# A change to a kernel

A Trainium2 kernel in raw Bass. Each change is traced through the code before it is run; then its result is given, and at the end why.

## The inputs

From the reference program:

~~~python
D_MODEL = 1024
BATCH = 1
SEQ = 1024
DEPTH = 1
DEC_BATCH = 8
DEC_SEQ = 1
PAST_LEN = 256
PAGE_SIZE = 128
HEAD_DIM = 64
DIL_PAIRS = ((128, 1), (512, 4), (2048, 16))
N_DIL = 3
H_G = D_MODEL // 256
N_A_HEADS = N_DIL * H_G
H_B = D_MODEL // 128
A_W = N_A_HEADS * HEAD_DIM
B_W = H_B * HEAD_DIM
N_IN = 3 * A_W + 3 * B_W + 2 * D_MODEL
BLK = 128
Q_BLK = 128
ALIBI_MAX = 8.0
SB_BIAS_INIT = -6.0
N_GROUPS = 4
E_PER = 8
N_EXPERTS = N_GROUPS * E_PER
TOP_K = 2
D_EXPERT = D_MODEL // 2
PLE_DIM = 256
EPS = 1e-6
kernel_name = 'dilated_stickbreak_hmoe_decoder_step'
_drawn_inputs = setup_inputs
def setup_inputs(seed: int = 0) -> dict:
    key = jax.random.key(seed)
    ks = iter(jax.random.split(key, 40))
    nrm = lambda shape, scale: jax.random.normal(next(ks), shape, jnp.float32) * scale
    gain = lambda shape: 1.0 + nrm(shape, 0.02)
    n_pages = PAST_LEN // PAGE_SIZE
    used = DEC_BATCH * n_pages
    n_pool = used + max(1, used // 4)
    page_table = jax.random.permutation(next(ks), n_pool)[:used].reshape(DEC_BATCH, n_pages).astype(jnp.int32)
    return {
        'x_prompt': nrm((BATCH, SEQ, D_MODEL), 1.0),
        'x_sample': nrm((DEC_BATCH, DEC_SEQ, D_MODEL), 1.0),
        'cache_win1': nrm((DEPTH, DEC_BATCH, min(DIL_PAIRS[0][0], PAST_LEN), 2, H_G, HEAD_DIM), 1.0),
        'cache_win2': nrm((DEPTH, DEC_BATCH, min(DIL_PAIRS[1][0], PAST_LEN), 2, H_G, HEAD_DIM), 1.0),
        'cache_win3': nrm((DEPTH, DEC_BATCH, min(DIL_PAIRS[2][0], PAST_LEN), 2, H_G, HEAD_DIM), 1.0),
        'cache_sb': nrm((DEPTH, n_pool, PAGE_SIZE, 2, H_B, HEAD_DIM), 1.0),
        'page_table': page_table,
        'p_prompt': nrm((DEPTH, BATCH, SEQ, PLE_DIM), 1.0),
        'p_sample': nrm((DEPTH, DEC_BATCH, DEC_SEQ, PLE_DIM), 1.0),
        'g_mix': gain((DEPTH, D_MODEL)),
        'w_in': nrm((DEPTH, D_MODEL, N_IN), D_MODEL ** -0.5),
        'w_oa': nrm((DEPTH, H_G * HEAD_DIM, D_MODEL), (H_G * HEAD_DIM) ** -0.5),
        'w_ob': nrm((DEPTH, B_W, D_MODEL), B_W ** -0.5),
        'b_sb': SB_BIAS_INIT + nrm((DEPTH, H_B), 0.5),
        'w_out': nrm((DEPTH, D_MODEL, D_MODEL), D_MODEL ** -0.5),
        'g_moe': gain((DEPTH, D_MODEL)),
        'w_rg': nrm((DEPTH, D_MODEL, N_GROUPS), D_MODEL ** -0.5),
        'b_rg': nrm((DEPTH, N_GROUPS), 0.01),
        'w_re': nrm((DEPTH, D_MODEL, N_GROUPS * E_PER), D_MODEL ** -0.5),
        'b_re': nrm((DEPTH, N_GROUPS * E_PER), 0.01),
        'w_up': nrm((DEPTH, N_EXPERTS, D_MODEL, D_EXPERT), D_MODEL ** -0.5),
        'w_gate': nrm((DEPTH, N_EXPERTS, D_MODEL, D_EXPERT), D_MODEL ** -0.5),
        'w_down': nrm((DEPTH, N_EXPERTS, D_EXPERT, D_MODEL), D_EXPERT ** -0.5),
        'g_ple': gain((DEPTH, D_MODEL)),
        'w_pg': nrm((DEPTH, D_MODEL, D_MODEL), D_MODEL ** -0.5),
        'w_pp': nrm((DEPTH, PLE_DIM, D_MODEL), PLE_DIM ** -0.5),
        'g_final': gain((D_MODEL,)),
    }
def setup_inputs(seed=0):
    import zlib
    import numpy as np
    out = dict(_drawn_inputs(seed))
    spreads = {}
    factors = {'g_mix': 2.838,
     'b_sb': 2.972,
     'b_rg': 24.183,
     'b_re': 13.815,
     'g_ple': 59.159,
     'g_final': 7.838,
     'cache_sb': 8.0,
     'g_moe': 3.97}
    for name, (base, spread) in spreads.items():
        noise = np.random.default_rng([zlib.crc32(name.encode()), seed]).standard_normal(out[name].shape)
        drawn = base * np.exp(spread * noise) if base else spread * noise
        out[name] = __import__('jax').numpy.asarray(drawn.astype(out[name].dtype))
    for name, factor in factors.items():
        out[name] = (out[name] * factor).astype(out[name].dtype)
    return out
~~~

## The kernel

This version passes the check below. Parts that the changes do not touch are left out, as marked.

~~~python
from contextlib import ExitStack
import concourse.bass as bass
from concourse import mybir
F32 = mybir.dt.float32
F32R = mybir.dt.float32r
I32 = mybir.dt.int32
ALU = mybir.AluOpType
ACT = mybir.ActivationFunctionType
AX = mybir.AxisListType.X
P = 128
D = 1024
KD = D // P
SEQ = 1024
# ... lines 14 to 16 left out
TT = QT + 1
# ... lines 18 to 34 left out
KF = FE // P
# ... lines 36 to 41 left out
NB = MAXBLK + MAXBLK % 2
# ... lines 43 to 47 left out
def need(eng, sem, value):
    if not isinstance(value, int) or value > 0:
        eng.wait_ge(sem, value)
# ... lines 51 to 62 left out
def rows(t):
    return P if t < QT else DEC
def products(pe, out, w_high, w_low, m_high, m_low, first, last):
    pe.matmul(out, w_low, m_high, start=first, stop=False)
    pe.matmul(out, w_high, m_low, start=False, stop=False)
    return pe.matmul(out, w_high, m_high, start=False, stop=last)
def norm_in(nc, g, x_of):
    ctx = ExitStack()
    with ctx:
        sb = lambda n, s, d=F32: ctx.enter_context(nc.sbuf_tensor(n, s, d))
        sem = lambda n: ctx.enter_context(nc.semaphore(n))
# ... lines 74 to 76 left out
        sq = sb("n_sq", [P, D])
# ... lines 78 to 81 left out
        tp = [ctx.enter_context(nc.psum_tensor(f"n_tp{j}", [P, KD, P], F32)) for j in range(2)]
        x_in = [sem(f"n_x_in{j}") for j in range(R)]
        gm_in, ssq, mean, root, inv, scaled, turned, stored = map(sem, (
# ... lines 85 to 95 left out
        def _(act):
            for t in range(TT):
# ... lines 98 to 101 left out
                act.activation(sq[0:r, :], xt[0:r, t % R, :], ACT.Square,
                               accum_out=ss[0:r, t:t + 1]).then_inc(ssq, 1)
# ... lines 104 to 187 left out
def project(nc, g):
    ctx = ExitStack()
    with ctx:
        sb = lambda n, s, d=F32: ctx.enter_context(nc.sbuf_tensor(n, s, d))
        sem = lambda n: ctx.enter_context(nc.semaphore(n))
# ... lines 193 to 200 left out
        tp = [ctx.enter_context(nc.psum_tensor(f"p_tp{j}", [P, 4, P], F32)) for j in range(2)]
# ... lines 202 to 205 left out
        acc_full, zc_full, tail_full, tail_read, tp_full, zk_full, wh_full, wl_full, uh_full, ul_full = map(sem, (
# ... lines 207 to 210 left out
        u, uh, ul, ident, zT, ztok = g["u"], g["uh"], g["ul"], g["ident"], g["zT"], g["ztok"]
# ... lines 212 to 270 left out
        def _(pe):
            def turn(it, b, kept):
                pe.wait_ge(zc_full, it * 2 * NSPLIT + (b + 1) * NSPLIT)
                for n, (t0, m) in enumerate(GROUPS if kept else ()):
                    need(pe, zk_full, it * 4 + (2 * b + n - 1 - 4 * QUERIES))
                    for t in range(t0, t0 + m):
                        last = pe.transpose(tp[n][:, t - t0, :], zc[:, b, t * P:(t + 1) * P], ident[:, :])
                    last.then_inc(tp_full, 1)
                need(pe, tail_read, it * 2 + (b - 1))
                if not (final(it) and b == 1):
                    pe.wait_ge(zc_full, it * 2 * NSPLIT + (b + 1) * NSPLIT + 1)
                pe.transpose(tail[b], zc[:, b, SEQ:NT], ident[:, :]).then_inc(tail_full, 1)
# ... lines 283 to 394 left out
def stick_and_gates(nc, g, c0):
    ctx = ExitStack()
    with ctx:
        sb = lambda n, s, d=F32: ctx.enter_context(nc.sbuf_tensor(n, s, d))
        sem = lambda n: ctx.enter_context(nc.semaphore(n))
        ps = lambda n, s: ctx.enter_context(nc.psum_tensor(n, s, F32))
        ORDER = (7, 0, 6, 1, 5, 2, 4, 3)
        PAIRS = H_B // 2
# ... lines 403 to 422 left out
        gate = g["spare"]
        S = ps("s_S", [P, 2, HALF])
        tp = [ps(f"s_tp{j}", [P, 512]) for j in range(2)]
# ... lines 426 to 431 left out
        tp_full, tp_read, o_full, o_read = map(sem, ("s_tp_full", "s_tp_read", "s_o_full", "s_o_read"))
# ... lines 433 to 435 left out
        gwh_full, gwl_full, acc_full, gate_full = map(sem, ("s_wh_full", "s_wl_full", "s_acc_full", "s_gate_full"))
        ident, zT, ztok, obT, uh, ul, gT = (g[n] for n in ("ident", "zT", "ztok", "obT", "uh", "ul", "gT"))
# ... lines 438 to 447 left out
        for st in range(STEPS):
# ... lines 449 to 500 left out
        def _(pe):
# ... lines 502 to 511 left out
            def turn(u):
                pe.wait_ge(al_full, u + 1)
                for n, (t0, m) in enumerate(turn_groups(unit(u)[2] + 1)):
                    need(pe, tp_read, first[u] + n - 1)
                    for t in range(m):
                        last = pe.transpose(tp[(first[u] + n) % 2][:, t * P:(t + 1) * P],
                                            z[:, u % ZB, (t0 + t) * P:(t0 + t + 1) * P], ident[:, :])
                    last.then_inc(tp_full, 1)
# ... lines 520 to 655 left out
def dilated(nc, g):
    ctx = ExitStack()
    with ctx:
        sb = lambda n, s, d=F32: ctx.enter_context(nc.sbuf_tensor("d_" + n, s, d))
        sem = lambda n: ctx.enter_context(nc.semaphore("d_" + n))
        ps = lambda n, s: ctx.enter_context(nc.psum_tensor("d_" + n, s, F32))
        PAIRS = H_G // 2
# ... lines 663 to 727 left out
        inv = sb("inv", [P, PAIRS, SEQ])
# ... lines 729 to 740 left out
        tp = [ps(f"tp{b}", [P, 512]) for b in range(2)]
# ... lines 742 to 748 left out
        s_full, row_full, joint_step, nm_full, p_full, tp_full, o_full, oa_read, ob_read, fin = map(sem, (
# ... lines 750 to 754 left out
        wo_in, y_out = ([sem(f"{n}{b}") for b in range(2)] for n in ("wo_in", "y_out"))
# ... lines 756 to 763 left out
        ident, zT, ztok, oaT, obT, ybT = g["ident"], g["zT"], g["ztok"], g["oaT"], g["obT"], g["ybT"]
# ... lines 765 to 852 left out
        def _(pe):
# ... lines 854 to 867 left out
            def turn(a):
                p_, u = place(a)
                for b in range(2):
                    pe.wait_ge(p_full, 2 * a + b + 1)
                    need(pe, pT_full[b], a)
                    for t in range(width(u) // P):
                        c = START[u] + t * P
                        last = pe.transpose(tp[b][:, t * P:(t + 1) * P], row[:, b, c:c + P], ident[:, :])
                    last.then_inc(tp_full, 1)
# ... lines 877 to 958 left out
        def _(act):
# ... lines 960 to 990 left out
            for s in range(LAST):
# ... lines 992 to 1004 left out
                if s in at_exp:
# ... lines 1006 to 1008 left out
                    for b in range(2):
                        r = row[:, b, START[u]:START[u + 1]]
                        act.activation(r, r, ACT.Exp, scale=SCALE, bias=one(nm, p_, b, u),
                                       accum_out=one(den, p_, b, u)).then_inc(p_full, 1)
# ... lines 1013 to 1015 left out
        def _(dve):
# ... lines 1017 to 1033 left out
            for s in range(LAST):
# ... lines 1035 to 1057 left out
                if s in at_score:
                    a = at_score[s]
                    p_, u = place(a)
                    for b in range(2):
# ... lines 1062 to 1073 left out
                        dve.tensor_tensor_reduce(out=dst, in0=table, in1=src, scale=1.0, scalar=NEG, op0=ALU.add,
                                                 op1=ALU.max, accum_out=one(mst, p_, b, u)).then_inc(row_full, 1)
# ... lines 1076 to 1079 left out
                if s in at_sum:
                    p_ = at_sum[s]
                    dve.wait_ge(sum_full, p_ + 1)
                    dve.tensor_tensor(total[:, p_, :, :], den[:, p_, 0, :, :], sum_ps, ALU.add).then_inc(total_step, 1)
# ... lines 1084 to 1089 left out
                if s in at_done:
# ... lines 1091 to 1093 left out
                    dve.tensor_tensor(oaT[:, p_, 0:SEQ], acc[:, p_, :], inv[:, p_, :], ALU.mult).then_inc(fin, 1)
def decode_and_gates(nc, g, chunks):
    ctx = ExitStack()
    with ctx:
        sb = lambda n, s, d=F32: ctx.enter_context(nc.sbuf_tensor(n, s, d))
        sem = lambda n: ctx.enter_context(nc.semaphore(n))
        ps = lambda n, s: ctx.enter_context(nc.psum_tensor(n, s, F32))
# ... lines 1101 to 1126 left out
        gate = g["spare"]
        small = g["spare_small"]
        st = small[0:BHD, 0:2 * P].rearrange("p (x n) -> p x n", x=2)
# ... lines 1130 to 1162 left out
        gwh_full, gwl_full, acc_full, gate_full = map(sem, ("g_wh_full", "g_wl_full", "g_acc_full", "g_gate_full"))
        ident, ztok, oaT, obT, uh, ul, gT = (g[n] for n in ("ident", "ztok", "oaT", "obT", "uh", "ul", "gT"))
# ... lines 1165 to 1243 left out
        def _(dve):
# ... lines 1245 to 1253 left out
            def dilated_scores(x):
# ... lines 1255 to 1257 left out
                dve.tensor_reduce(s[:, x, :], K[:, x, :, :].rearrange("p b (h d) -> p (b h) d", d=HD), AX,
                                  ALU.add).then_inc(scored, 1)
# ... lines 1260 to 1286 left out
            def stick_scores(b):
# ... lines 1288 to 1293 left out
                for x in range(PG):
                    dve.tensor_reduce(es[:, x, b, :], PK[:, b, x, :].rearrange("p (h d) -> p h d", d=HD), AX,
                                      ALU.add).then_inc(es_full, 1)
# ... lines 1297 to 1332 left out
        def _(act):
# ... lines 1334 to 1342 left out
            def evict(grp):
# ... lines 1344 to 1350 left out
                act.activation(gate[:, c % 2, x * NS:(x + 1) * NS], acc[grp % 3][:, 0:NS], ACT.Copy).then_inc(gate_full, 1)
                if x == NSPLIT - 1:
                    act.wait_ge(gate_full, grp + 1)
                    act.dma_start(gT[c, :, :], gate[:, c % 2, :]).then_inc(g_out[c % 2], 16)
# ... lines 1355 to 1361 left out
            for n in range(STEPS):
# ... lines 1363 to 1368 left out
                if n == S_SCORES_T:
# ... lines 1370 to 1374 left out
                    act.activation(ew, ew, ACT.Exp, scale=-1.0).then_inc(t_full, 1)
# ... lines 1376 to 1461 left out
def merge_and_residual(nc, g, x_of):
    ctx = ExitStack()
    with ctx:
        sb = lambda n, s, d=F32: ctx.enter_context(nc.sbuf_tensor(n, s, d))
        sem = lambda n: ctx.enter_context(nc.semaphore(n))
        ps = lambda n, s: ctx.enter_context(nc.psum_tensor(n, s, F32))
# ... lines 1468 to 1490 left out
        OA, SPARE = CB * NT, (CB + 2) * NT
        sq = flat2[:, OA:OA + D]
# ... lines 1493 to 1498 left out
        st = sb("r_st", [P, 3, TT])
        acc = [ps(f"r_acc{j}", [P, D]) for j in range(2)]
        tp = ps("r_tp", [P, KD // 2, P])
# ... lines 1502 to 1507 left out
        oh_full, ol_full, woh_full, wol_full, sig_full, full, pa_full, pb_full, summed, mh_full, ml_full = map(sem, (
            "m_oh_full", "m_ol_full", "m_wh_full", "m_wl_full", "m_sig_full", "m_full", "m_pa_full", "m_pb_full", "m_summed",
            "m_mh_full", "m_ml_full"))
        wh_full, wl_full, small_in, acc_full, h_full, ssq, mean, root, inv, u2_full, tp_full, u2T_full, lg_full, lg_read, cleared = \
# ... lines 1512 to 1514 left out
        logit, oaT, gT, ybT, ident = g["logit"], g["oaT"], g["gT"], g["ybT"], g["ident"]
# ... lines 1516 to 1530 left out
        def _(sp):
# ... lines 1532 to 1539 left out
            def load_x(t):
# ... lines 1541 to 1543 left out
                sp.dma_start(xt[t % XT][0:rows(t), :], x_of(t)).then_inc(x_in[t % XT], 16)
# ... lines 1545 to 1574 left out
        def _(pe):
            def group(j):
# ... lines 1577 to 1581 left out
                for i in range(q):
                    cols = slice((c + i) * P, (c + i + 1) * P)
# ... lines 1584 to 1587 left out
            def turn(v, half):
                r = rows(v)
                if half == 0:
                    pe.wait_ge(u2_full, v + 1)
                need(pe, u2T_full, 2 * v + half)
                for k in range(KD // 2):
                    at = (half * KD // 2 + k) * P
                    last = pe.transpose(tp[:, k, 0:r], u2[0:r, v % 2, at:at + P], ident[0:r, 0:r])
                last.then_inc(tp_full, 1)
# ... lines 1597 to 1607 left out
            for t in range(TT):
# ... lines 1609 to 1611 left out
                for k in range(KD):
                    if t == 0:
                        pe.wait_ge(wl_full, k + 1)
                    for c in range(2):
                        cols = slice(c * 512, (c + 1) * 512)
# ... lines 1617 to 1633 left out
        def _(act):
            def opened(j):
# ... lines 1636 to 1638 left out
                act.activation(two, two, ACT.Sigmoid).then_inc(sig_full, 1)
# ... lines 1640 to 1648 left out
            def square(t):
                r = rows(t)
                act.wait_ge(h_full, t + 1)
                act.activation(sq[0:r, :], xt[t % XT][0:r, :], ACT.Square, accum_out=st[0:r, 0, t:t + 1]).then_inc(ssq, 1)
                act.dma_start(g["h_kept"][t * P:t * P + r, :], xt[t % XT][0:r, :]).then_inc(h_out[t % XT], 16)
            def norm_root(t):
                r = rows(t)
                act.wait_ge(mean, t + 1)
                act.activation(st[0:r, 1, t:t + 1], st[0:r, 1, t:t + 1], ACT.Sqrt).then_inc(root, 1)
# ... lines 1658 to 1692 left out
        def _(dve):
            def gated(j):
                _, _, q, _, n = GROUPS[j]
                dve.wait_ge(sig_full, j + 1)
                dve.tensor_tensor(part(j, 1), part(j, 1), part(j, 2), ALU.mult).then_inc(pb_full, 1)
                dve.wait_ge(full, j + 1)
                dve.tensor_tensor(part(j, 0), part(j, 0), bank[j % 2][:, 0:q * n], ALU.mult).then_inc(pa_full, 1)
                dve.wait_ge(pa_full, j + 1)
                dve.wait_ge(pb_full, j + 1)
                dve.tensor_tensor(part(j, 2), part(j, 0), part(j, 1), ALU.add).then_inc(summed, 1)
# ... lines 1703 to 1708 left out
            def added(t):
# ... lines 1710 to 1712 left out
                dve.tensor_tensor(xt[t % XT][0:r, :], xt[t % XT][0:r, :], acc[t % 2][0:r, :], ALU.add).then_inc(h_full, 1)
            def norm_mean(t):
                r = rows(t)
                dve.wait_ge(ssq, t + 1)
                dve.tensor_scalar(st[0:r, 1, t:t + 1], st[0:r, 0, t:t + 1], 1.0 / D, EPS, ALU.mult, ALU.add).then_inc(mean, 1)
            def normed(t):
                r = rows(t)
                dve.wait_ge(root, t + 1)
                dve.reciprocal(st[0:r, 2, t:t + 1], st[0:r, 1, t:t + 1]).then_inc(inv, 1)
                dve.wait_ge(inv, t + 1)
                if t == 0:
                    dve.wait_ge(small_in, 16 * 5)
                need(dve, tp_full, 2 * (t - 1))
                need(dve, moved[t % 2], 16 * (t // 2))
                dve.scalar_tensor_tensor(out=u2[0:r, t % 2, :], in0=xt[t % XT][0:r, :], scalar=st[0:r, 2, t:t + 1],
                                         in1=gm[0:r, :], op0=ALU.mult, op1=ALU.mult).then_inc(u2_full, 1)
            def turned(v):
                r = rows(v)
                need(dve, lg_full, v)
                for half in range(2):
                    dve.wait_ge(tp_full, 2 * v + half + 1)
                    dve.tensor_copy(u2T[:, half * KD // 2:(half + 1) * KD // 2, 0:r], tp[:, :, 0:r]).then_inc(u2T_full, 1)
            def biased(v):
                r = rows(v)
                dve.wait_ge(lg_full, v + 1)
                dve.tensor_tensor(logit[0:r, v, :], lg[0:r, 0:NR], br[0:r, :], ALU.add).then_inc(lg_read, 1)
# ... lines 1739 to 1795 left out
def route(nc, g, p_all, p_last):
    ctx = ExitStack()
    with ctx:
        sb = lambda n, s, d=F32: ctx.enter_context(nc.sbuf_tensor("t_" + n, s, d))
        sem = lambda n: ctx.enter_context(nc.semaphore("t_" + n))
# ... lines 1801 to 1819 left out
        inv, second, token, pad, row = (sb(n, [P, NB]) for n in ("inv", "second", "token", "pad", "row"))
# ... lines 1821 to 1823 left out
        pps = flat2[:, (TT - 2) * D:TT * D].rearrange("p (b n) -> p b n", b=2)
# ... lines 1825 to 1890 left out
        def _(act):
            def halves(t):
# ... lines 1893 to 1899 left out
            def keep(t):
# ... lines 1901 to 1903 left out
                act.activation(pps[0:r, t % 2, :], pp[t % 2][0:r, :], ACT.Copy).then_inc(pps_full, 1)
                act.wait_ge(pps_full, t + 1)
                act.dma_start(g["pp_kept"][t * P:t * P + r, :], pps[0:r, t % 2, :]).then_inc(pp_out[t % 2], 16)
            def high(n, half):
                act.wait_ge(g[f"x_w{n}_in"][half], 16)
                act.activation(g[f"x_w{n}h"][:, HALVES[half], :], g["x_w" + n][:, HALVES[half], :], ACT.Copy)\
                    .then_inc(g[f"x_{n}h_full"], 1)
# ... lines 1911 to 1928 left out
        def _(pe):
            def turn(t):
                r = rows(t)
                if t == 0:
                    pe.wait_ge(p_in, 32)
                need(pe, pT_full, t - 1)
                for k in range(KP):
                    last = pe.transpose(tpp[t % 2][:, k, 0:r], pt[0:r, t, k * P:(k + 1) * P], g["ident"][0:r, 0:r])
                last.then_inc(tpp_full, 1)
            def product(t):
# ... lines 1939 to 1945 left out
                for c in range(2):
                    cols = slice(c * 512, (c + 1) * 512)
# ... lines 1948 to 1972 left out
        def _(dve):
# ... lines 1974 to 2006 left out
            then(dve.tensor_reduce(cnt[:, :], tot[:, :, :].rearrange("p t e -> p e t"), AX, ALU.add))
            then(dve.tensor_tensor(cmp9[:, :, :], cnt[:, :].unsqueeze(2).to_broadcast([P, NE, TT]),
                                   thr[:, 0:TT].unsqueeze(1).to_broadcast([P, NE, TT]), ALU.is_gt))
            then(dve.tensor_reduce(nblk[:, :], cmp9[:, :, :], AX, ALU.add))
            then(dve.tensor_tensor_scan(nbi[:, :], nblk[:, :], zero[:, :], 0.0, ALU.add, ALU.add))
            then(dve.tensor_tensor(nbe[:, :], nbi[:, :], nblk[:, :], ALU.subtract))
            then(dve.tensor_scalar(c32[:, :], nbi[:, :], me[:, :], None, ALU.is_le))
            then(dve.tensor_reduce(metaf[:, 0:1], c32[:, :], AX, ALU.add))
# ... lines 2015 to 2017 left out
            then(dve.tensor_reduce(metaf[:, 2:3], cmpm[:, :], AX, ALU.add))
            then(dve.tensor_scalar(metaf[:, 2:3], metaf[:, 2:3], -float(MINPAIR), None, ALU.add))
# ... lines 2020 to 2022 left out
            for t in range(TT - 1):
                then(dve.tensor_tensor(run[:, t + 1, :], run[:, t, :], tot[:, t, :], ALU.add))
            then(dve.tensor_tensor(flat(pos), run[:, 0:TT, :].rearrange("p t e -> p (t e)"), rank_ps[:, 0:TT * NE],
                                   ALU.add))
            for c, oh in enumerate((oh1, oh2)):
                then(dve.tensor_tensor(a32[:, :, :], oh[:, :, :], pos[:, :, :], ALU.mult))
                then(dve.tensor_reduce(destf[:, c, :], a32[:, :, :], AX, ALU.add))
                then(dve.tensor_tensor(ge[:, c, :, :], wide(destf[:, c, :], NB + 1), over_t(thr[:, 0:NB + 1], NB + 1),
                                       ALU.is_ge))
                then(dve.tensor_reduce(blk[:, c, :], ge[:, c, :, 1:NB + 1], AX, ALU.add))
                then(dve.scalar_tensor_tensor(out=slot[:, c, :], in0=blk[:, c, :], scalar=-float(P),
                                              in1=destf[:, c, :], op0=ALU.mult, op1=ALU.add))
# ... lines 2035 to 2039 left out
            then(dve.tensor_copy(inv[:, :], inv_ps[:, :]))
            then(dve.scalar_tensor_tensor(out=pad[:, :], in0=inv[:, :], scalar=0.0, in1=past[:, :],
                                          op0=ALU.is_equal, op1=ALU.mult))
            then(dve.tensor_scalar(second[:, :], inv[:, :], float(NT), -float(NT), ALU.is_gt, ALU.mult))
            then(dve.tensor_tensor(token[:, :], inv[:, :], second[:, :], ALU.add))
            then(dve.tensor_tensor(token[:, :], token[:, :], pad[:, :], ALU.add))
            then(dve.tensor_scalar(token[:, :], token[:, :], -1.0, None, ALU.add))
            dve.tensor_copy(from_token[:, :], token[:, :]).then_inc(listed, 1)
            then(dve.scalar_tensor_tensor(out=row[:, :], in0=pad[:, :], scalar=-1.0, in1=inv[:, :],
                                          op0=ALU.add, op1=ALU.add))
            then(dve.tensor_copy(to_row[:, :], row[:, :]))
            dve.wait_ge(gexp, 1)
            then(dve.tensor_reduce(gden[:, :], a4[:, :, :], AX, ALU.add))
            dve.wait_ge(eexp, 1)
            then(dve.tensor_scalar(m1[:, :], e2[:, :], 1.0, None, ALU.add))
# ... lines 2055 to 2057 left out
def experts(nc, g):
    ctx = ExitStack()
    with ctx:
        sb = lambda n, s, d=F32: ctx.enter_context(nc.sbuf_tensor("x_" + n, s, d))
        sem = lambda n: ctx.enter_context(nc.semaphore("x_" + n))
        ps = lambda n, s: ctx.enter_context(nc.psum_tensor("x_" + n, s, F32))
# ... lines 2064 to 2076 left out
        d_in, y_out = ([sem(f"{n}{b}") for b in range(2)] for n in ("d_in", "y_out"))
# ... lines 2078 to 2085 left out
        xs, ys, meta_row, ident, from_token, to_row = (g[n] for n in ("xs", "ys", "meta_row", "ident", "from_token", "to_row"))
# ... lines 2087 to 2138 left out
        def _(pe):
            def turn(new, b, it):
                pe.wait_ge(x_in[b], it * 16 + 16)
                by_k = x[:, b, :].rearrange("t (p k) -> t k p", k=KD)
                need(pe, xl_full, new)
                for k in range(KD):
                    last = pe.transpose(tpx[:, k, :], by_k[:, k, :], ident[:, :])
                last.then_inc(tpx_full, 1)
            def gate_or_up(n, bank, wh, wl, cut, full):
                for k in range(KD):
                    if k % 4 == 0:
                        pe.wait_ge(cut, n * 2 + (k // 4 + 1))
                    last = products(pe, bank[:, :], xh[:, k, :], xl[:, k, :], wh[:, k, :], wl[:, k, :],
                                    k == 0, k == KD - 1)
                last.then_inc(full, 1)
            def gate(n):
# ... lines 2155 to 2160 left out
            def turn_hidden(n):
                pe.wait_ge(hm_full, n + 1)
                need(pe, hl_full, n)
                by_k = hm[:, :].rearrange("t (p k) -> t k p", k=KF)
                for k in range(KF):
                    last = pe.transpose(tph[:, k, :], by_k[:, k, :], ident[:, :])
                last.then_inc(tph_full, 1)
            def down(n, b, it):
                pe.wait_ge(hl_full, n + 1)
                need(pe, y_read, n * 2)
                for k in range(KF):
                    pe.wait_ge(dl_full, n * KF + (k + 1))
                    for c in range(2):
                        cols = slice(c * 512, (c + 1) * 512)
                        last = products(pe, Y[c][:, :], hh[:, k, :], hl[:, k, :], wdh[:, k, cols], wdl[:, k, cols],
                                        k == 0, k == KF - 1)
                last.then_inc(d_used, 1)
            def step(it, j):
                one, two = lag(it, j, 1), lag(it, j, 2)
                if one:
                    gate(one[0])
# ... lines 2182 to 2185 left out
                turn(it * 2 + j, j, it)
                if two:
                    down(*two)
            def end(np_):
                last = np_ * 2 - 1
                gate(last)
# ... lines 2192 to 2198 left out
        def _(act):
            def sigmoid(n):
                act.wait_ge(g_full, n + 1)
                need(act, gs_full, n)
                act.activation(sg[:, :], G[:, :], ACT.Sigmoid).then_inc(sg_full, 1)
# ... lines 2204 to 2216 left out
            def output(n, b, it):
                act.wait_ge(d_used, n + 1)
                need(act, y_out[b], it * 16)
# ... lines 2220 to 2254 left out
        def _(dve):
# ... lines 2256 to 2262 left out
            def gated(n):
                dve.wait_ge(sg_full, n + 1)
                need(dve, hm_full, n)
                dve.tensor_tensor(gs[:, :], sg[:, :], G[:, :], ALU.mult).then_inc(gs_full, 1)
# ... lines 2267 to 2280 left out
            def step(it, j):
# ... lines 2282 to 2285 left out
                if one:
                    gated(one[0])
# ... lines 2288 to 2296 left out
            def end(np_):
                last = np_ * 2 - 1
                low_down(last - 1, 0)
                gated(last)
# ... lines 2301 to 2310 left out
        def _(pool):
# ... lines 2312 to 2319 left out
            def scatter(n, b, it):
                need(pool, y_out[b], it * 16)
# ... lines 2322 to 2325 left out
                pool.indirect_dma_start(ys[0:ASG, :], bass.IndirectOffsetOnAxis(ap=idx[:, 1, b:b + 1], axis=0),
                                        y[:, b, :], None, bounds_check=ASG - 1, oob_is_err=False).then_inc(y_out[b], 16)
            def step(it, j):
                if not (isinstance(it, int) and it == 0):
                    gather(it * 2 + j, j, it)
                four = lag(it, j, 4)
                if four:
                    scatter(*four)
            def end(np_):
                for back in range(4):
                    scatter(np_ * 2 - 4 + back, back % 2, np_ - 2 + back // 2)
                for b in range(2):
                    pool.wait_ge(y_out[b], np_ * 16)
            passes(pool, step, end)
def finish(nc, g, y_of):
    ctx = ExitStack()
    with ctx:
        sb = lambda n, s, d=F32: ctx.enter_context(nc.sbuf_tensor("f_" + n, s, d))
        sem = lambda n: ctx.enter_context(nc.semaphore("f_" + n))
        ps = lambda n, s: ctx.enter_context(nc.psum_tensor("f_" + n, s, F32))
        C = D // 2
        h = g["u2"]
        hs_in = [sem(f"h_in{t}") for t in range(TT)]
        wpgh, wpgl = (g["x_wgh"], g["x_wuh"]), (g["x_wgl"], g["x_wul"])
        freed = [g[n][:, :, :].rearrange("p k n -> p (k n)").rearrange("p (b n) -> p b n", b=4) for n in ("x_wg", "x_wu")]
        gp = sb("gp", [P, KD])
# ... lines 2352 to 2370 stand in the diff
        def _(sp):
            sp.dma_start(gp[:, :], g["g_ple"].rearrange("a (p k) -> (a p) k", p=P)).then_inc(gp_in, 16)
            def load_h(t):
                sp.dma_start(h[0:rows(t), t, :], g["h_kept"][t * P:t * P + rows(t), :]).then_inc(hs_in[t], 16)
            def load_pps(t):
                sp.dma_start(pps[0:rows(t), t % 2, :], g["pp_kept"][t * P:t * P + rows(t), :]).then_inc(pps_in[t % 2], 16)
            load_h(0)
            sp.wait_ge(y_in[0], 32)
            load_h(1)
            sp.dma_start(gf[:, :], g["g_final"].unsqueeze(0).broadcast_to([P, D])).then_inc(gf_in, 16)
            sp.wait_ge(y_in[1], 32)
            for t in range(2):
                load_pps(t)
            for t in range(2, TT):
                load_h(t)
            for v in range(TT):
                sp.wait_ge(yo_full, v + 1)
                sp.dma_start(y_of(v), yo[0:rows(v), v % 2, :]).then_inc(y_out[v % 2], 16)
                if v + 2 < TT:
                    load_pps(v + 2)
            for b in range(2):
                sp.wait_ge(y_out[b], 16 * len(range(b, TT, 2)))
        @block.gpsimd
        def _(pool):
            for t in range(TT):
                if t == 1:
                    pool.wait_ge(y_in[0], 32)
                need(pool, mix, 2 * (t - 1))
                for c in range(2):
                    pool.dma_start(y2[0:rows(t), t % 2, c, :], ys[c * NT + t * P:c * NT + t * P + rows(t), :])\
# ... lines 2401 to 2432 stand in the diff
                r = rows(t)
# ... lines 2434 to 2468 stand in the diff
                dve.wait_ge(y_in[t % 2], 32 * (t // 2 + 1))
                for c in range(2):
# ... lines 2471 to 2498 stand in the diff
                dve.tensor_tensor(yo[0:r, v % 2, :], sig[0:r, v % 2, :], pps[0:r, v % 2, :], ALU.mult)\
# ... lines 2500 to 2532 stand in the diff
        def dram(n, s, d=F32):
            return nc.dram_tensor(n, s, d, kind="Internal").ap()
        def sb(n, s, d=F32):
            return ctx.enter_context(nc.sbuf_tensor(n, s, d))
        weights = ExitStack()
        def held(n, s, d=F32):
            return weights.enter_context(nc.sbuf_tensor(n, s, d))
        g = dict(g)
        g["zT"] = dram("zT", (CHUNKS, P, NT))
        g["ztok"] = dram("ztok", (NT, QKV))
        g["gT"] = nc.dram_tensor("gT", (2 * KD, P, NT), F32, kind="Internal").ap()
        g["xs"] = nc.dram_tensor("xs", (NT, D), F32, kind="Internal").ap()
        g["ys"] = nc.dram_tensor("ys", (ASG, D), F32, kind="Internal").ap()
        g["h_kept"] = dram("h_kept", (NT, D))
        g["ybT"] = dram("ybT", (KD, P, NT))
        g["pp_kept"] = dram("pp_kept", (NT, D))
        g["maxes"] = dram("maxes", (H_G // 2, 4, 2, SEQ))
        g["meta"] = nc.dram_tensor("meta", (P, 4), I32, kind="Internal").ap()
        g["ident"] = sb("ident", [P, P])
        g["ident_set"] = ctx.enter_context(nc.semaphore("ident_set"))
        g["pool_dma"] = [ctx.enter_context(nc.semaphore("pool_dma_" + n)) for n in (
            "ztok_out0", "ztok_out1", "rows_moved", "y_out0", "y_out1", "y_in0", "y_in1")]
        opening = {"qkv_in": [ctx.enter_context(nc.semaphore(f"s_qkv_in{j}")) for j in range(2)],
                   "gw_in": ctx.enter_context(nc.semaphore("s_g_w_in"))}
        for n in ("decode_out", "stick_out"):
            g[n] = [ctx.enter_context(nc.semaphore(f"{n}{j}")) for j in range(2)]
        g["kept"] = ctx.enter_context(nc.semaphore("kept"))
# ... lines 2560 to 2569 left out
        uh = nc.sbuf_tensor("uh", [P, KD, NT], F32R, side="right")
        g["uh"] = uh.__enter__()
        ul = nc.sbuf_tensor("ul", [P, KD, NT], F32R, side="right")
# ... lines 2573 to 2654 left out
~~~

## The check

Each version is built for the chip and then run in the instruction-level simulator with its race detector on. The run must end, and the outputs must be finite and agree with the reference within bounds. A version can fail by a data race, a semaphore race, a deadlock, NaN or inf, wrong values, a read of memory that it has not written, or a refusal by the build. The simulator fills memory that was never written with NaN and refuses most reads of bytes that still belong to an earlier tile.

## Change 1, to the kernel above

~~~diff
--- before.py
+++ after.py
@@ -2352,19 +2352,20 @@
         gf = sb("gf", [P, D])
         y2 = sb("y2", [P, 2, 2, D])
         sq = g["x_x"][:, 0, :]
-        st = sb("st", [P, 6, TT])
-        un, sig, pps, yo = (freed[j][:, 2 * i:2 * i + 2, :] for j in range(2) for i in range(2))
+        st = sb("st", [P, 7, TT])
+        _, sig, pps, yo = (freed[j][:, 2 * i:2 * i + 2, :] for j in range(2) for i in range(2))
         uT = g["x_x"][:, 1, :].rearrange("p (k n) -> p k n", k=KD)
         uTh, uTl = (sb(n, [P, 2, KD, P], F32R) for n in ("uTh", "uTl"))
         tp = ps("tp", [P, KD, P])
         gate = ps("gate", [P, D])
-        gp_in, gf_in, ssq, mean, root, inv, un_full, tp_full, uT_full, uTh_full, uTl_full, \
+        gp_in, gf_in, ssq, mean, root, inv, tp_full, uT_full, uTh_full, uTl_full, \
             gate_full, sig_full, mix, h_full, ssq2, mean2, \
             root2, inv2, yo_full = map(sem, (
-                "gp_in", "gf_in", "ssq", "mean", "root", "inv", "un_full", "tp_full", "uT_full", "uTh_full",
+                "gp_in", "gf_in", "ssq", "mean", "root", "inv", "tp_full", "uT_full", "uTh_full",
                 "uTl_full", "gate_full", "sig_full", "mix", "h_full", "ssq2", "mean2", "root2", "inv2", "yo_full"))
         pps_in, y_out = ([sem(f"{n}{b}") for b in range(2)] for n in ("pps_in", "y_out"))
         y_in = g["pool_dma"][5:7]
+        halves = sem("halves")
         wt, ys, ident = (g[n] for n in ("wt", "ys", "ident"))
         block = ctx.enter_context(nc.Block())
         @block.sync
@@ -2401,32 +2402,38 @@
                         .then_inc(y_in[t % 2], 16)
         @block.tensor
         def _(pe):
-            for t in range(TT + 1):
-                if t < TT:
-                    r = rows(t)
-                    pe.wait_ge(un_full, t + 1)
-                    need(pe, uT_full, t)
-                    by_k = un[:, t % 2, :].rearrange("t (p k) -> t k p", k=KD)
-                    for k in range(KD):
-                        last = pe.transpose(tp[:, k, 0:r], by_k[0:r, k, :], ident[0:r, 0:r])
-                    last.then_inc(tp_full, 1)
-                if t >= 1:
-                    v, r = t - 1, rows(t - 1)
-                    pe.wait_ge(uTl_full, v + 1)
-                    for c in range(2):
-                        need(pe, sig_full, (v - 1) * 2 + c + 1)
-                        cols = slice(c * C, (c + 1) * C)
-                        for k in range(KD):
-                            last = products(pe, gate[0:r, cols], uTh[:, v % 2, k, 0:r], uTl[:, v % 2, k, 0:r],
-                                            wpgh[c][:, k, :], wpgl[c][:, k, :], k == 0, k == KD - 1)
-                        last.then_inc(gate_full, 1)
+            def turn(t):
+                r = rows(t)
+                pe.wait_ge(mix, 2 * t + 2)
+                need(pe, uT_full, t)
+                by_k = h[:, t, :].rearrange("t (p k) -> t k p", k=KD)
+                for k in range(KD):
+                    last = pe.transpose(tp[:, k, 0:r], by_k[0:r, k, :], ident[0:r, 0:r])
+                last.then_inc(tp_full, 1)
+            def gated_half(v, c):
+                r = rows(v)
+                need(pe, sig_full, (v - 1) * 2 + c + 1)
+                pe.wait_ge(uTl_full, v + 1)
+                cols = slice(c * C, (c + 1) * C)
+                for k in range(KD):
+                    last = products(pe, gate[0:r, cols], uTh[:, v % 2, k, 0:r], uTl[:, v % 2, k, 0:r],
+                                    wpgh[c][:, k, :], wpgl[c][:, k, :], k == 0, k == KD - 1)
+                last.then_inc(gate_full, 1)
+            turn(0)
+            for v in range(TT):
+                gated_half(v, 0)
+                if v + 1 < TT:
+                    turn(v + 1)
+                gated_half(v, 1)
         @block.scalar
         def _(act):
+            def square(t):
+                r = rows(t)
+                act.wait_ge(mix, 2 * t + 2)
+                need(act, ssq2, t - 1)
+                act.activation(sq[0:r, :], h[0:r, t, :], ACT.Square, accum_out=st[0:r, 0, t:t + 1]).then_inc(ssq, 1)
             def norm_root(t):
                 r = rows(t)
-                act.wait_ge(mix, 2 * t + 2)
-                need(act, ssq2, t - 3)
-                act.activation(sq[0:r, :], h[0:r, t, :], ACT.Square, accum_out=st[0:r, 0, t:t + 1]).then_inc(ssq, 1)
                 act.wait_ge(mean, t + 1)
                 act.activation(st[0:r, 1, t:t + 1], st[0:r, 1, t:t + 1], ACT.Sqrt).then_inc(root, 1)
             def high_parts(t):
@@ -2434,35 +2441,52 @@
                 need(act, gate_full, 2 * (t - 1))
                 act.wait_ge(uT_full, t + 1)
                 act.activation(uTh[:, t % 2, :, 0:r], uT[:, :, 0:r], ACT.Copy).then_inc(uTh_full, 1)
-            def gate_out(v):
+            def gate_out(v, c):
                 r = rows(v)
-                need(act, h_full, 2 * (v - 1) - 1)
-                for c in range(2):
-                    act.wait_ge(gate_full, 2 * v + c + 1)
-                    act.activation(sig[0:r, v % 2, c * C:(c + 1) * C], gate[0:r, c * C:(c + 1) * C], ACT.Sigmoid)\
-                        .then_inc(sig_full, 1)
+                if c == 0:
+                    act.wait_ge(inv, v + 1)
+                    need(act, h_full, 2 * (v - 1) - 1)
+                act.wait_ge(gate_full, 2 * v + c + 1)
+                act.activation(sig[0:r, v % 2, c * C:(c + 1) * C], gate[0:r, c * C:(c + 1) * C], ACT.Sigmoid,
+                               scale=st[0:r, 2, v:v + 1]).then_inc(sig_full, 1)
+            def last_square(v):
+                r = rows(v)
+                if v < TT - 1:
+                    act.wait_ge(h_full, 2 * v + 2)
+                    act.wait_ge(ssq, v + 2)
+                    act.activation(sq[0:r, :], h[0:r, v, :], ACT.Square, accum_out=st[0:r, 3, v:v + 1]).then_inc(ssq2, 1)
+                else:
+                    act.activation(st[0:r, 1, v:v + 1], st[0:r, 1, v:v + 1], ACT.Sqrt)
+                    for c in range(2):
+                        act.wait_ge(h_full, 2 * v + 2 * c + 2)
+                        act.activation(sq[0:r, c * C:(c + 1) * C], h[0:r, v, c * C:(c + 1) * C], ACT.Square,
+                                       accum_out=st[0:r, 3 + 3 * c, v:v + 1]).then_inc(ssq2, 1)
             def last_root(v):
                 r = rows(v)
-                act.wait_ge(h_full, 2 * v + 2)
-                act.wait_ge(ssq, min(v + 4, TT))
-                act.activation(sq[0:r, :], h[0:r, v, :], ACT.Square, accum_out=st[0:r, 3, v:v + 1]).then_inc(ssq2, 1)
                 act.wait_ge(mean2, v + 1)
                 act.activation(st[0:r, 4, v:v + 1], st[0:r, 4, v:v + 1], ACT.Sqrt).then_inc(root2, 1)
+            square(0)
             norm_root(0)
             high_parts(0)
+            square(1)
             norm_root(1)
-            for t in range(1, TT + 2):
-                if t < TT:
-                    high_parts(t)
-                if t + 1 < TT:
-                    norm_root(t + 1)
-                if t >= 2:
-                    last_root(t - 2)
-                if t <= TT:
-                    gate_out(t - 1)
+            for v in range(TT + 1):
+                if v >= 1:
+                    last_square(v - 1)
+                    if v + 1 < TT:
+                        square(v + 1)
+                    last_root(v - 1)
+                if v + 1 < TT:
+                    if v >= 1:
+                        norm_root(v + 1)
+                if v < TT:
+                    gate_out(v, 0)
+                if v + 1 < TT:
+                    high_parts(v + 1)
+                if v < TT:
+                    gate_out(v, 1)
         @block.vector
         def _(dve):
-            dve.wait_ge(gp_in, 16)
             def mixed(t):
                 r = rows(t)
                 dve.wait_ge(hs_in[t], 16)
@@ -2471,28 +2495,30 @@
                     dve.scalar_tensor_tensor(out=h[0:r, t, :], in0=y2[0:r, t % 2, c, :], scalar=wt[0:r, c, t:t + 1],
                                              in1=h[0:r, t, :], op0=ALU.mult, op1=ALU.add).then_inc(mix, 1)
                     dve.wait_ge(mix, 2 * t + c + 1)
-            def normed(t):
+            def norm_mean(t):
                 r = rows(t)
                 dve.wait_ge(ssq, t + 1)
                 dve.tensor_scalar(st[0:r, 1, t:t + 1], st[0:r, 0, t:t + 1], 1.0 / D, EPS, ALU.mult,
                                   ALU.add).then_inc(mean, 1)
+            def norm_inv(t):
+                r = rows(t)
                 dve.wait_ge(root, t + 1)
                 dve.reciprocal(st[0:r, 2, t:t + 1], st[0:r, 1, t:t + 1]).then_inc(inv, 1)
-                dve.wait_ge(inv, t + 1)
-                need(dve, tp_full, t - 1)
-                dve.tensor_scalar(un[0:r, t % 2, :], h[0:r, t, :], st[0:r, 2, t:t + 1], None, ALU.mult)\
-                    .then_inc(un_full, 1)
             def turned(t):
                 r = rows(t)
                 dve.wait_ge(tp_full, t + 1)
                 need(dve, uTl_full, t)
                 dve.tensor_tensor(uT[:, :, 0:r], tp[:, :, 0:r], gp[:, :].unsqueeze(2).to_broadcast([P, KD, r]),
                                   ALU.mult).then_inc(uT_full, 1)
+            def low_parts(t):
+                r = rows(t)
                 dve.wait_ge(uTh_full, t + 1)
                 dve.tensor_tensor(uTl[:, t % 2, :, 0:r], uT[:, :, 0:r], uTh[:, t % 2, :, 0:r], ALU.subtract)\
                     .then_inc(uTl_full, 1)
             def gated(v):
                 r = rows(v)
+                if v == TT - 1:
+                    return last_gated(v)
                 dve.wait_ge(sig_full, 2 * v + 2)
                 dve.wait_ge(pps_in[v % 2], 16 * (v // 2 + 1))
                 need(dve, y_out[v % 2], 16 * (v // 2))
@@ -2500,33 +2526,57 @@
                     .then_inc(h_full, 1)
                 dve.wait_ge(h_full, 2 * v + 1)
                 dve.tensor_tensor(h[0:r, v, :], h[0:r, v, :], yo[0:r, v % 2, :], ALU.add).then_inc(h_full, 1)
-            def last_norm(v):
+            def last_gated(v):
                 r = rows(v)
+                dve.wait_ge(pps_in[v % 2], 16 * (v // 2 + 1))
+                dve.wait_ge(y_out[v % 2], 16 * (v // 2))
+                for c in range(2):
+                    cols = slice(c * C, (c + 1) * C)
+                    dve.wait_ge(sig_full, 2 * v + c + 1)
+                    dve.tensor_tensor(yo[0:r, v % 2, cols], sig[0:r, v % 2, cols], pps[0:r, v % 2, cols], ALU.mult)\
+                        .then_inc(h_full, 1)
+                    dve.wait_ge(h_full, 2 * v + 2 * c + 1)
+                    dve.tensor_tensor(h[0:r, v, cols], h[0:r, v, cols], yo[0:r, v % 2, cols], ALU.add).then_inc(h_full, 1)
+            def last_mean(v):
+                r = rows(v)
+                if v == TT - 1:
+                    dve.wait_ge(ssq2, v + 2)
+                    dve.tensor_tensor(st[0:r, 3, v:v + 1], st[0:r, 3, v:v + 1], st[0:r, 6, v:v + 1], ALU.add).then_inc(halves, 1)
+                    dve.wait_ge(halves, 1)
                 dve.wait_ge(ssq2, v + 1)
                 dve.tensor_scalar(st[0:r, 4, v:v + 1], st[0:r, 3, v:v + 1], 1.0 / D, EPS, ALU.mult,
                                   ALU.add).then_inc(mean2, 1)
+            def last_norm(v):
+                r = rows(v)
                 dve.wait_ge(root2, v + 1)
                 dve.reciprocal(st[0:r, 5, v:v + 1], st[0:r, 4, v:v + 1]).then_inc(inv2, 1)
                 dve.wait_ge(inv2, v + 1)
                 dve.scalar_tensor_tensor(out=yo[0:r, v % 2, :], in0=h[0:r, v, :], scalar=st[0:r, 5, v:v + 1],
                                          in1=gf[0:r, :], op0=ALU.mult, op1=ALU.mult).then_inc(yo_full, 1)
             mixed(0)
-            normed(0)
+            dve.wait_ge(gp_in, 16)
             turned(0)
+            norm_mean(0)
+            norm_inv(0)
+            low_parts(0)
             mixed(1)
-            normed(1)
+            norm_mean(1)
+            norm_inv(1)
             dve.wait_ge(gf_in, 16)
-            for t in range(1, TT + 2):
-                if t < TT:
-                    turned(t)
-                if t + 1 < TT:
-                    mixed(t + 1)
-                if t >= 2:
-                    gated(t - 2)
-                if t + 1 < TT:
-                    normed(t + 1)
-                if t >= 2:
-                    last_norm(t - 2)
+            for v in range(TT + 1):
+                if v >= 1:
+                    gated(v - 1)
+                    if v + 1 < TT:
+                        mixed(v + 1)
+                    last_mean(v - 1)
+                    if v + 1 < TT:
+                        norm_mean(v + 1)
+                    last_norm(v - 1)
+                    if v + 1 < TT:
+                        norm_inv(v + 1)
+                if v + 1 < TT:
+                    turned(v + 1)
+                    low_parts(v + 1)
 def build(nc, g):
     ctx = ExitStack()
     with ctx:
~~~

### Trace

1. Hunks in order.
- Declarations: `st` grows from 6 to 7 planes of `TT`; `un` becomes `_`; semaphore `un_full` goes and `halves` arrives.
- PE: `turn(t)` transposes raw `h[:, t, :]` after `mix`; `gated_half(v, c)` is split per bank of `gate`, with `turn(v + 1)` between halves.
- ACT: `square`, `last_square` are cut from `norm_root`, `last_root`; `gate_out(v, c)` gains `scale=st[0:r, 2, v:v + 1]`; the last tile squares in halves, with an extra unsignalled `Sqrt` on `st[0:r, 1, v:v + 1]`; loop reordered.
- DVE: `gp_in` wait moved; the `un` write removed; `norm_mean`, `norm_inv`, `low_parts`, `last_mean` split off.
- DVE: `last_gated`, a sum of `st` planes 3 and 6, and a new loop.

2. Declarations. Left-hand names: ten to `uTl_full`, six to `mean2`, three to `yo_full`, 19. Strings: nine, then ten, 19, in the same order. `st` grows by 36 bytes per partition, so no space sum is needed. Plane index 3 + 3*1 = 6 fits in 7. `_` takes the former `un` slot; `sig`, `pps` and `yo` keep their places. `_` is then rebound by the block functions, and nothing reads it as data.

3. Arithmetic. Before, `un = h * inv` was transposed, multiplied by `gp` and projected. Now `uT = h^T * gp`, `gate = uT^T @ w`, and the sigmoid takes `scale * gate`. The scale is per token. `gate[0:r, ...]` has tokens on partitions, and `st[0:r, 2, v:v+1]` is `[r, 1]` fp32 on the same partitions. The Trainium skill's ScalarE page gives `func(scale * in + bias)` with a per-partition pointer scale, so the operand is legal and the result equal up to rounding. The three-product split has a relative error that a row scale does not change.

4. PE reads `h`. Writer: `mixed(t)`, second write makes `mix` 2t+2; `turn(t)` waits for exactly that. Who overwrites `h[:, t, :]` next? `gated(t)`, after `sig_full >= 2t+2`; that requires `gate_full >= 2t+2`, whose matmuls follow `turn(t)` on PE, and MATMULs complete in program order by the TensorE page. For t = 8 the first overwrite is after `sig_full >= 17`, hence `gate_full >= 17`, again after `turn(8)`. ACT's `square(t)` also reads `h`; DVE passed `ssq >= t+1` in `norm_mean(t)` before `gated(t)`. Closed.

5. `tp`, `uT`. `turn(t)` needs `uT_full >= t`, so `turned(t-1)` has finished with both banks. `turned(t)` needs `uTl_full >= t`; `low_parts(t-1)` had waited for `uTh_full >= t`, so both readers of `uT` are done. `low_parts(t)` reads `uT` after `uTh_full >= t+1`, which implies `uT_full >= t+1`, covering the same-engine read after write.

6. `uTh`, `uTl` two slots. `high_parts(t)` needs `gate_full >= 2(t-1)`: for t = 2 that is 2, both halves of tile 0. For t = 8 it is 14, both halves of tile 6. `low_parts(t)` inherits this through `uTh_full`. PE waits for `uTl_full >= v+1` in each half.

7. `gate` banks. `[P, D]` fp32 is two 2 KiB banks, one per c. `gated_half(v, c)` needs `sig_full >= (v-1)*2+c+1`: for v = 1, c = 0 it is 1, the read of bank 0 of tile 0; v = 1, c = 1 is 2; v = 8 gives 15 and 16. `gate_out(v, c)` waits for 2v+c+1. Within one bank PE and ACT alternate strictly; `start` is per bank, so the accumulation groups do not share one.

8. `sq` on ACT, written by a chain of instructions on one engine. square(0), then `norm_root(0)` waits for `mean >= 1`, which implies `ssq >= 1`, then square(1). last_square(0) waits for `ssq >= 2`; square(2) needs `ssq2 >= 1`; last_square(1) waits for `ssq >= 3`. At v = 7: last_square(6) waits for 8, square(8) needs `ssq2 >= 7`. last_square(7) waits for `ssq >= 9`, the final count. Tile 8's halves come after `last_root(7)` waited for `mean2 >= 8`, implying `ssq2 >= 8`. The two halves are disjoint columns.

9. The unsignalled Sqrt at v = 8. It reads and writes `st[0:8, 1, 8]`. Can DVE still be reading it? `norm_inv(8)` is the reader and raises `inv` to 9; `gate_out(8, 0)` waited for `inv >= 9` earlier on ACT. That also proves `root >= 9`, so the engine's own earlier write has landed. Nothing reads the value afterwards, and the input is a positive root, so no NaN arises.

10. `h_full` for the last tile. Tiles 0 to 7 give 16. `last_gated`: product 17, waits 17, sum 18; product 19, waits 19, sum 20. ACT waits for 18 and 20. `ssq2` becomes 9, then 10. `last_mean(8)` waits for `v + 2` = 10, adds plane 6 into plane 3, waits for `halves`, then finds 9 already met. All these semaphores have one incrementing engine. `last_norm(8)` reads both halves of `h` with `h_full >= 20` implied.

11. `sig`, `yo`, `pps`. `gate_out(v, 0)` needs `h_full >= 2v-3`: the product of tile v-2, which is the reader of the slot; for v = 8 it is 13, tile 6. The c = 1 half follows on ACT. `last_gated` waits for `y_out[0] >= 64`, the four stores of tiles 0, 2, 4, 6, and `pps_in[0] >= 80`, five loads. `last_norm(v)` overwrites `yo` after `ssq2` implied that the sum had read it.

12. Does the prologue cycle? mixed(0) makes `mix` 2; PE turn(0); `gp_in`; turned(0). ACT square(0), DVE norm_mean(0), ACT norm_root(0), DVE norm_inv(0), ACT high_parts(0) (`uT_full` 1), DVE low_parts(0). mixed(1), square(1), norm_mean(1), norm_root(1), norm_inv(1). `gp` has its first use in turned(0), after the wait.
Trip v = 0: PE gated_half(0,0) and turn(1) with `mix` 4; turned(1); ACT gate_out(0,0), high_parts(1); low_parts(1); PE half (0,1), ACT gate_out(0,1). No cycle.

13. Trip v = 1: DVE gated(0) on `sig_full` 2, mixed(2) to `mix` 6; ACT last_square(0), square(2); DVE last_mean(0), norm_mean(2); ACT last_root(0), norm_root(2); DVE last_norm(0), norm_inv(2). PE gated_half(1,0) on `sig_full` 1 and `uTl_full` 2, turn(2) on `mix` 6; turned(2); ACT gate_out(1,0), then high_parts(2) on `gate_full` 2 and `uT_full` 3; low_parts(2). Trip 7 repeats this with `mix` 18. Trip 8 has gated(7), last_square(7), last_root(7), last_norm(7), then gate_out(8, 0) with `inv` 9. Trip 9 runs only the last tile. The pool's `need(pool, mix, 2 * (t - 1))` is fed two tiles ahead: t = 3 needs 4, available in the prologue.

14. Weighing: no count, slot or bank is left open. The riskiest new access is PE's read of `h[:, t, :]`, which DVE later updates in place; `dve.wait_ge(sig_full, 2 * v + 2)`, or per half `2 * v + c + 1`, closes it. Second is the unsignalled Sqrt, closed by `act.wait_ge(inv, v + 1)`. The remaining risk is rounding under a large `g_ple`, where the scale order changes nothing in relative terms. The forecast is a pass.

Verdict before the run: it passes the check (chance of passing: 92 in 100).

### Result

The version passed the check. It also gave the right result on a Trainium2 chip.

## Why change 1 passed

A near version deadlocked:

~~~text
DeadlockException: Deadlock detected!
simulate(): machine quiescent with 17 timeline(s) still parked — deadlock:
  core 0 I-13730: parked on SemWait { wait: SyncWait { sync_type: semaphore, id: 165, ant_name: Some("f_yo_full"), wait_mode: sem_ge_imm, wait_value: Some(1), wait_reg: None }, receive_overhead_ns: 0 }
  core 0 I-13773: parked on SemWait { wait: SyncWait { sync_type: semaphore, id: 215, ant_name: Some("f_mix"), wait_mode: sem_ge_imm, wait_value: Some(8), wait_reg: None }, receive_overhead_ns: 8 }
[cut]
~~~

From that version to this one (the hunks that bear on the fault; 4 others are left out):

~~~diff
--- before.py
+++ after.py
@@ -2430,5 +2431,5 @@
                 r = rows(t)
                 act.wait_ge(mix, 2 * t + 2)
-                need(act, ssq2, t - 2)
+                need(act, ssq2, t - 1)
                 act.activation(sq[0:r, :], h[0:r, t, :], ACT.Square, accum_out=st[0:r, 0, t:t + 1]).then_inc(ssq, 1)
             def norm_root(t):
@@ -2451,7 +2452,14 @@
             def last_square(v):
                 r = rows(v)
-                act.wait_ge(h_full, 2 * v + 2)
-                act.wait_ge(ssq, min(v + 3, TT))
-                act.activation(sq[0:r, :], h[0:r, v, :], ACT.Square, accum_out=st[0:r, 3, v:v + 1]).then_inc(ssq2, 1)
+                if v < TT - 1:
+                    act.wait_ge(h_full, 2 * v + 2)
+                    act.wait_ge(ssq, v + 2)
+                    act.activation(sq[0:r, :], h[0:r, v, :], ACT.Square, accum_out=st[0:r, 3, v:v + 1]).then_inc(ssq2, 1)
+                else:
+                    act.activation(st[0:r, 1, v:v + 1], st[0:r, 1, v:v + 1], ACT.Sqrt)
+                    for c in range(2):
+                        act.wait_ge(h_full, 2 * v + 2 * c + 2)
+                        act.activation(sq[0:r, c * C:(c + 1) * C], h[0:r, v, c * C:(c + 1) * C], ACT.Square,
+                                       accum_out=st[0:r, 3 + 3 * c, v:v + 1]).then_inc(ssq2, 1)
             def last_root(v):
                 r = rows(v)
~~~

The fragile place is the scratch `sq` on the scalar queue. It is written by `square(t)` for every tile and by `last_square(v)`, so each write that overlaps the previous one needs a wait or an explicit drain that proves the previous one complete. Such a wait must not name a count raised only further down the same queue.

In the loop `last_square(v - 1)` stands before `square(v + 1)`. When `last_square(0)` is reached only `square(0)` and `square(1)` have been issued, so `ssq` can reach 2. Its wait `act.wait_ge(ssq, v + 2)` asks for exactly 2. `need(act, ssq2, t - 1)` then makes `square(2)` wait for `ssq2` 1, which `last_square(0)` supplies.

The near version asked for `min(v + 3, TT)`, which is 3 at v = 0. The third increment belongs to `square(2)`, behind the wait in program order, so the scalar engine waited on itself. `ssq2` stayed 0, `last_mean(0)` and `last_norm(0)` never finished, and the store loop stayed on `f_yo_full` 1, as the message prints. `mixed(2)` had left `f_mix` at 6. The park on 8 is likely the Pool's `need(pool, mix, 2 * (t - 1))` at t = 5. The scalar wait itself is not in the printed part of the message.

The deciding rule comes from the code: on one in-order queue, a wait may not need an increment issued after it.

The trace in hindsight. The forecast was right. Step 8 decided it: it walks square(0), square(1), last_square(0) on `ssq >= 2`, then square(2) on `ssq2 >= 1`, up to `ssq >= 9` for last_square(7). The near version had one too many in these `ssq` waits, except the last, where `min(v + 3, TT)` also gives 9. Steps 12 and 13 confirm the first trips across the engines.

The result settles the doubts about the unsignalled `Sqrt` and the raw `h` transpose under the large `g_ple` for the simulated inputs, and the separate chip run also gave right values. The counts use TT = 9, from the printed `TT = QT + 1` with QT = 8; the line that defines QT is left out.

To carry over. When square-like writes to a shared scratch are reordered on one engine, recount for the first trip how many increments have been issued above each wait, and check that the wait's value equals the last write before it and never one below it.
